# Last attention group: reordered sample path, output-projection jobs and first layer norm on the tensor, scalar and vector engines, with sample scores placed in another PSUM bank

A Trainium2 kernel in raw Bass, reviewed for correctness before it was run.

## The reference

~~~python
import jax, jax.numpy as jnp
from jax import lax
import numpy as np
D_MODEL = 1024
BATCH = 1
SEQ = 1024
DEPTH = 2
DEC_BATCH = 8
DEC_SEQ = 1
PAST_LEN = 1024
PAGE_SIZE = 128
N_MIXERS = 2
N_ATTN_LAYERS = (DEPTH + N_MIXERS - 1) // N_MIXERS
N_RET_LAYERS = DEPTH // N_MIXERS
ATTN_HEAD_DIM = 64
ATTN_HEADS = D_MODEL // ATTN_HEAD_DIM
ATTN_KV_HEADS = 4
WINDOW = 128
ROPE_THETA = 10000.0
RET_KEY_DIM = 256
RET_HEADS = D_MODEL // RET_KEY_DIM
RET_VALUE_DIM = 2 * RET_KEY_DIM
RET_CHUNK = 128
D_FF = 256 * ((8 * D_MODEL // 3 + 255) // 256)
CONV_WIDTH = 3
LN_EPS = 1e-5
GN_EPS = 1e-5
DEEPNORM_ALPHA = (2.0 * DEPTH) ** 0.25
DEEPNORM_BETA = (8.0 * DEPTH) ** -0.25
kernel_name = 'swa_sink_retention_convffn_step'
def layer_norm(x, g, b):
    xf = x.astype(jnp.float32)
    mu = jnp.mean(xf, axis=-1, keepdims=True)
    var = jnp.mean(jnp.square(xf - mu), axis=-1, keepdims=True)
    return ((xf - mu) * lax.rsqrt(var + LN_EPS) * g + b).astype(x.dtype)
def rope(x, pos):
    half = x.shape[-1] // 2
    inv_freq = ROPE_THETA ** (-jnp.arange(half, dtype=jnp.float32) / half)
    ang = pos.astype(jnp.float32)[:, None] * inv_freq[None, :]
    cos = jnp.cos(ang)[:, None, :]
    sin = jnp.sin(ang)[:, None, :]
    xf = x.astype(jnp.float32)
    x1, x2 = xf[..., :half], xf[..., half:]
    return jnp.concatenate([x1 * cos - x2 * sin, x2 * cos + x1 * sin], axis=-1).astype(x.dtype)
def retention_rotate(x, pos):
    d = x.shape[-1]
    angle = 1.0 / (10000.0 ** jnp.linspace(0.0, 1.0, d // 2, dtype=jnp.float32))
    ang = pos.astype(jnp.float32)[:, None] * angle[None, :]
    cos = jnp.cos(ang)[:, None, :]
    sin = jnp.sin(ang)[:, None, :]
    x1, x2 = x[..., 0::2], x[..., 1::2]
    return jnp.stack([x1 * cos - x2 * sin, x2 * cos + x1 * sin], axis=-1).reshape(x.shape)
def sink_attention(q, k, v, qpos, kpos, sinks):
    lead = q.shape[:-3]
    tq = q.shape[-3]
    group = ATTN_HEADS // ATTN_KV_HEADS
    qg = q.reshape(*lead, tq, ATTN_KV_HEADS, group, ATTN_HEAD_DIM)
    s = jnp.einsum('...qkgd,...skd->...kgqs', qg, k).astype(jnp.float32) * (ATTN_HEAD_DIM ** -0.5)
    rel = qpos[..., :, None] - kpos[..., None, :]
    valid = (kpos[..., None, :] >= 0) & (rel >= 0) & (rel <= WINDOW)
    s = jnp.where(valid[..., None, None, :, :], s, -jnp.inf)
    sink = sinks.astype(jnp.float32).reshape(ATTN_KV_HEADS, group, 1, 1)
    m = jnp.maximum(jnp.max(s, axis=-1, keepdims=True), sink)
    p = jnp.exp(s - m)
    w = p / (jnp.sum(p, axis=-1, keepdims=True) + jnp.exp(sink - m))
    o = jnp.einsum('...kgqs,...skd->...qkgd', w.astype(v.dtype), v)
    return o.reshape(*lead, tq, ATTN_HEADS, ATTN_HEAD_DIM)
def attn_project(x, w_qkv):
    b, t, _ = x.shape
    qkv = x @ w_qkv
    nq = ATTN_HEADS * ATTN_HEAD_DIM
    nkv = ATTN_KV_HEADS * ATTN_HEAD_DIM
    q = qkv[..., :nq].reshape(b, t, ATTN_HEADS, ATTN_HEAD_DIM)
    k = qkv[..., nq:nq + nkv].reshape(b, t, ATTN_KV_HEADS, ATTN_HEAD_DIM)
    v = qkv[..., nq + nkv:].reshape(b, t, ATTN_KV_HEADS, ATTN_HEAD_DIM)
    return q, k, v
def swa_prompt(x, w_qkv, sinks, w_o):
    b, t, _ = x.shape
    nb = t // WINDOW
    pos = jnp.arange(t)
    q, k, v = attn_project(x, w_qkv)
    q = rope(q, pos)
    k = rope(k, pos)
    def band(z):
        zb = z.reshape(b, nb, WINDOW, ATTN_KV_HEADS, ATTN_HEAD_DIM)
        prev = jnp.concatenate([jnp.zeros_like(zb[:, :1]), zb[:, :-1]], axis=1)
        return jnp.concatenate([prev, zb], axis=2)
    qb = q.reshape(b, nb, WINDOW, ATTN_HEADS, ATTN_HEAD_DIM)
    qpos = pos.reshape(nb, WINDOW)
    kpos = qpos[:, :1] - WINDOW + jnp.arange(2 * WINDOW)[None, :]
    o = sink_attention(qb, band(k), band(v), qpos, kpos, sinks)
    out = o.reshape(b, t, ATTN_HEADS * ATTN_HEAD_DIM) @ w_o
    return out, k[:, t - WINDOW:], v[:, t - WINDOW:]
def swa_sample(x, k_buf, v_buf, w_qkv, sinks, w_o):
    b, t, _ = x.shape
    pos = PAST_LEN + jnp.arange(t)
    q, k, v = attn_project(x, w_qkv)
    q = rope(q, pos)
    k = rope(k, pos)
    kc = jnp.concatenate([k_buf.astype(k.dtype), k], axis=1)
    vc = jnp.concatenate([v_buf.astype(v.dtype), v], axis=1)
    kpos = PAST_LEN - WINDOW + jnp.arange(WINDOW + t)
    o = sink_attention(q, kc, vc, pos, kpos, sinks)
    out = o.reshape(b, t, ATTN_HEADS * ATTN_HEAD_DIM) @ w_o
    return out, kc[:, t:], vc[:, t:]
def retention_chunkwise(q, k, v, s0, chunk):
    b, t, h, dk = q.shape
    dv = v.shape[-1]
    nc = t // chunk
    log_gamma = jnp.log(1.0 - 2.0 ** (-5.0 - jnp.arange(RET_HEADS, dtype=jnp.float32)))
    idx = jnp.arange(chunk, dtype=jnp.float32)
    rel = idx[:, None] - idx[None, :]
    decay_in = jnp.where(rel[None] >= 0, jnp.exp(log_gamma[:, None, None] * jnp.maximum(rel, 0.0)[None]), 0.0)
    q_decay = jnp.exp(log_gamma[None, :] * (idx[:, None] + 1.0))
    k_decay = jnp.exp(log_gamma[None, :] * (chunk - 1.0 - idx[:, None]))
    chunk_decay = jnp.exp(log_gamma * chunk)
    qc = jnp.moveaxis(q.reshape(b, nc, chunk, h, dk), 1, 0)
    kc = jnp.moveaxis(k.reshape(b, nc, chunk, h, dk), 1, 0)
    vc = jnp.moveaxis(v.reshape(b, nc, chunk, h, dv), 1, 0)
    def step(s, inp):
        qi, ki, vi = inp
        inner = jnp.einsum('bihd,bjhd->bhij', qi, ki) * decay_in
        o = jnp.einsum('bhij,bjhe->bihe', inner, vi)
        o = o + jnp.einsum('bihd,bhde->bihe', qi, s) * q_decay[None, :, :, None]
        s = s * chunk_decay[None, :, None, None] + jnp.einsum('bjhd,bjhe->bhde', ki * k_decay[None, :, :, None], vi)
        return s, o
    s_new, o = lax.scan(step, s0, (qc, kc, vc))
    return jnp.moveaxis(o, 0, 1).reshape(b, t, h, dv), s_new
def retention_mixer(x, s0, pos, chunk, w_in, w_o):
    b, t, _ = x.shape
    hcat = x @ w_in
    nqk = RET_HEADS * RET_KEY_DIM
    nv = RET_HEADS * RET_VALUE_DIM
    q = hcat[..., :nqk].reshape(b, t, RET_HEADS, RET_KEY_DIM).astype(jnp.float32)
    k = hcat[..., nqk:2 * nqk].reshape(b, t, RET_HEADS, RET_KEY_DIM).astype(jnp.float32)
    v = hcat[..., 2 * nqk:2 * nqk + nv].reshape(b, t, RET_HEADS, RET_VALUE_DIM).astype(jnp.float32)
    g = hcat[..., 2 * nqk + nv:].astype(jnp.float32)
    q = retention_rotate(q, pos)
    k = retention_rotate(k, pos) * (RET_KEY_DIM ** -0.5)
    o, s_new = retention_chunkwise(q, k, v, s0.astype(jnp.float32), chunk)
    mu = jnp.mean(o, axis=-1, keepdims=True)
    var = jnp.mean(jnp.square(o - mu), axis=-1, keepdims=True)
    o = ((o - mu) * lax.rsqrt(var + GN_EPS)).reshape(b, t, nv)
    out = (jax.nn.silu(g) * o).astype(x.dtype) @ w_o
    return out, s_new
def conv_ffn(x, buf, w_in, conv_w, conv_b, w_out):
    t = x.shape[1]
    u = x @ w_in
    a, g = u[..., :D_FF], u[..., D_FF:]
    ext = jnp.concatenate([buf.astype(a.dtype), a], axis=1)
    c = conv_b + ext[:, 0:t] * conv_w[0]
    for j in range(1, CONV_WIDTH):
        c = c + ext[:, j:j + t] * conv_w[j]
    h = jax.nn.silu(c) * g
    return h @ w_out, ext[:, t:]
def setup_inputs(seed: int = 0) -> dict:
    key = jax.random.key(seed)
    ks = jax.random.split(key, 20)
    def nrm(k, shape, scale):
        return jax.random.normal(k, shape, jnp.float32) * scale
    qkv_dim = (ATTN_HEADS + 2 * ATTN_KV_HEADS) * ATTN_HEAD_DIM
    ret_in_dim = 2 * RET_HEADS * RET_KEY_DIM + 2 * RET_HEADS * RET_VALUE_DIM
    return {
        'x_prompt': nrm(ks[0], (BATCH, SEQ, D_MODEL), 1.0),
        'x_sample': nrm(ks[1], (DEC_BATCH, DEC_SEQ, D_MODEL), 1.0),
        'cache_k_win': nrm(ks[2], (N_ATTN_LAYERS, DEC_BATCH, WINDOW, ATTN_KV_HEADS, ATTN_HEAD_DIM), 1.0),
        'cache_v_win': nrm(ks[3], (N_ATTN_LAYERS, DEC_BATCH, WINDOW, ATTN_KV_HEADS, ATTN_HEAD_DIM), 1.0),
        'state_ret': nrm(ks[4], (N_RET_LAYERS, DEC_BATCH, RET_HEADS, RET_KEY_DIM, RET_VALUE_DIM), 0.1),
        'state_conv': nrm(ks[5], (DEPTH, DEC_BATCH, CONV_WIDTH - 1, D_FF), 1.0),
        'attn_w_qkv': nrm(ks[6], (N_ATTN_LAYERS, D_MODEL, qkv_dim), D_MODEL ** -0.5),
        'attn_sinks': nrm(ks[7], (N_ATTN_LAYERS, ATTN_HEADS), 0.5),
        'attn_w_o': nrm(ks[8], (N_ATTN_LAYERS, ATTN_HEADS * ATTN_HEAD_DIM, D_MODEL), DEEPNORM_BETA * (ATTN_HEADS * ATTN_HEAD_DIM) ** -0.5),
        'ret_w_in': nrm(ks[9], (N_RET_LAYERS, D_MODEL, ret_in_dim), D_MODEL ** -0.5),
        'ret_w_o': nrm(ks[10], (N_RET_LAYERS, RET_HEADS * RET_VALUE_DIM, D_MODEL), DEEPNORM_BETA * (RET_HEADS * RET_VALUE_DIM) ** -0.5),
        'ffn_w_in': nrm(ks[11], (DEPTH, D_MODEL, 2 * D_FF), D_MODEL ** -0.5),
        'ffn_conv_w': nrm(ks[12], (DEPTH, CONV_WIDTH, D_FF), CONV_WIDTH ** -0.5),
        'ffn_conv_b': nrm(ks[13], (DEPTH, D_FF), 0.02),
        'ffn_w_out': nrm(ks[14], (DEPTH, D_FF, D_MODEL), DEEPNORM_BETA * D_FF ** -0.5),
        'ln_mix_g': 1.0 + nrm(ks[15], (DEPTH, D_MODEL), 0.02),
        'ln_mix_b': nrm(ks[16], (DEPTH, D_MODEL), 0.02),
        'ln_ffn_g': 1.0 + nrm(ks[17], (DEPTH, D_MODEL), 0.02),
        'ln_ffn_b': nrm(ks[18], (DEPTH, D_MODEL), 0.02),
    }
def reference(x_prompt, x_sample, cache_k_win, cache_v_win, state_ret, state_conv,
              attn_w_qkv, attn_sinks, attn_w_o, ret_w_in, ret_w_o,
              ffn_w_in, ffn_conv_w, ffn_conv_b, ffn_w_out,
              ln_mix_g, ln_mix_b, ln_ffn_g, ln_ffn_b):
    xp, xs = x_prompt, x_sample
    bp, tp = xp.shape[0], xp.shape[1]
    ts = xs.shape[1]
    pos_p = jnp.arange(tp)
    pos_s = PAST_LEN + jnp.arange(ts)
    kp_l, vp_l, ks_l, vs_l, rp_l, rs_l, cp_l, cs_l = [], [], [], [], [], [], [], []
    for i in range(DEPTH):
        j = i // N_MIXERS
        if i % N_MIXERS == 0:
            mp, kp, vp = swa_prompt(xp, attn_w_qkv[j], attn_sinks[j], attn_w_o[j])
            ms, ksm, vsm = swa_sample(xs, cache_k_win[j], cache_v_win[j], attn_w_qkv[j], attn_sinks[j], attn_w_o[j])
            kp_l.append(kp)
            vp_l.append(vp)
            ks_l.append(ksm)
            vs_l.append(vsm)
        else:
            s0 = jnp.zeros((bp, RET_HEADS, RET_KEY_DIM, RET_VALUE_DIM), jnp.float32)
            mp, rp = retention_mixer(xp, s0, pos_p, RET_CHUNK, ret_w_in[j], ret_w_o[j])
            ms, rs = retention_mixer(xs, state_ret[j], pos_s, ts, ret_w_in[j], ret_w_o[j])
            rp_l.append(rp)
            rs_l.append(rs)
        xp = layer_norm(DEEPNORM_ALPHA * xp + mp, ln_mix_g[i], ln_mix_b[i])
        xs = layer_norm(DEEPNORM_ALPHA * xs + ms, ln_mix_g[i], ln_mix_b[i])
        buf0 = jnp.zeros((bp, CONV_WIDTH - 1, D_FF), xp.dtype)
        fp, cp = conv_ffn(xp, buf0, ffn_w_in[i], ffn_conv_w[i], ffn_conv_b[i], ffn_w_out[i])
        fs, cs = conv_ffn(xs, state_conv[i], ffn_w_in[i], ffn_conv_w[i], ffn_conv_b[i], ffn_w_out[i])
        cp_l.append(cp)
        cs_l.append(cs)
        xp = layer_norm(DEEPNORM_ALPHA * xp + fp, ln_ffn_g[i], ln_ffn_b[i])
        xs = layer_norm(DEEPNORM_ALPHA * xs + fs, ln_ffn_g[i], ln_ffn_b[i])
    return (xp, xs,
            jnp.stack(kp_l), jnp.stack(vp_l), jnp.stack(rp_l), jnp.stack(cp_l),
            jnp.stack(ks_l), jnp.stack(vs_l), jnp.stack(rs_l), jnp.stack(cs_l))
_drawn_inputs = setup_inputs
def setup_inputs(seed=0):
    import zlib
    import numpy as np
    out = dict(_drawn_inputs(seed))
    spreads = {}
    factors = {'attn_sinks': 46.471, 'ffn_conv_b': 8.0}
    for name, (base, spread) in spreads.items():
        noise = np.random.default_rng([zlib.crc32(name.encode()), seed]).standard_normal(out[name].shape)
        drawn = base * np.exp(spread * noise) if base else spread * noise
        out[name] = __import__('jax').numpy.asarray(drawn.astype(out[name].dtype))
    for name, factor in factors.items():
        out[name] = (out[name] * factor).astype(out[name].dtype)
    return out
~~~

## The kernel before

This version passed the check below.

Parts that the change does not touch are left out, as marked.

~~~python
import math
import numpy as np
import concourse.bass as bass
from concourse import mybir
from contextlib import ExitStack
F32 = mybir.dt.float32
F32R = mybir.dt.float32r
ALU = mybir.AluOpType
ACT = mybir.ActivationFunctionType
AXX = mybir.AxisListType.X
P = 128
D = 1024
SEQ = 1024
NS = 8
TOK = SEQ + NS
KT = D // P
NCH = 3
CH = TOK // NCH
HD = 64
NG = 4
GH = 4
W = 128
NB = SEQ // W
RH = 4
RK = 256
RV = 512
FF = 2816
FT = FF // P
ALPHA = (2.0 * 2) ** 0.25
EPS = 1e-5
NEG = -1e30
LN_BIG = -3e38
SLAB = 1024
RAW = 3
NT = 12
BASE = 640
REGION = 165152
TOP = 229344
NI = RH * NB
BATCH = 2
TH = TOK // 2
TQ = TOK // 4
HALF = SLAB // 2
PAIRS_UP = FT - BATCH
H_PIECES = BATCH * NCH + PAIRS_UP
CONVS = 3 * H_PIECES
N_DOWN = 6
H_LOADS = N_DOWN * NCH
# ... lines 49 to 51 left out
UNIT_OF_PRODUCT = (0, 1, 3, 4, 2, 5, 6)
PRODUCT_OF_UNIT = (0, 1, 4, 2, 3, 5, 6)
SOURCE_OF_UNIT = ((0, 0), (0, 1), (1, 1), (1, 1), (0, 0), (0, 1), (1, 0))
SUM_OF_UNIT = (0, 0, 0, 1, 3, 4, 2)
PRODUCT_BANKS = ((0, 1, 3, 0, 2, 3, 0), (4, 5, 6, 4, 7, 6, 4))
# ... lines 57 to 96 left out
JOBS = job_order()
J = {key: n + 1 for n, key in enumerate(JOBS)}
# ... lines 99 to 144 left out
N_UNITS = len(UNITS)
U_LAST = N_UNITS - 4
# ... lines 147 to 153 left out
DUE = due_table()
UNIT_OF_SLAB = {}
RAW_END = {}
# ... lines 157 to 168 left out
LO_POOL, LO_NTH = lo_table()
# ... lines 170 to 183 left out
FFN_SEMS = {
# ... lines 185 to 190 left out
START = {name: count for name, (_, _, count) in FFN_SEMS.items()}
# ... lines 192 to 216 left out
EV = evac_table()
# ... lines 218 to 255 left out
BANK, BEFORE = bank_table()
PAIRS = [(key[1], key[2] // 2, key[3]) for key in JOBS if key[0] == "p" and key[2] in (1, 3)]
# ... lines 258 to 280 left out
FILL = fillers()
SEMS = ("w_mean raw_in0 raw_in1 raw_in2 hi_done lo_pool lo_done jobs x_in0 x_in1 x_in2 x_in3 c_in e_in g_in x_hi x_lo yadd "
# ... lines 283 to 285 left out
ATT_SEMS = ("table_in turn_in cache_in rope_t v_in v_fp qk back t_hi t_lo score shifted small small2 expd "
            "inv probs pt pt_in heads heads_hi heads_lo kv_out win_out s_sc s_scc "
            "s_tr s_mx s_ex s_p s_pt s_ptc s_o s_of s_oh s_ol dchain").split()
RET_SEMS = ("m_in dec_in cq0 cq1 cv cg0 cg1 turned q_hi q_lo v_hi v_lo k_hi k_lo inner inn i_hi i_lo kv state out_ "
# ... lines 290 to 297 left out
LAST_SPLIT = (3, 5)
SUM_TILES = 6
# ... lines 300 to 307 left out
PIECES = ((0, W), (W, 3 * W), (3 * W, 6 * W), (6 * W, TOK))
KR, VR = 3, 6
class Kit:
    pass
def build(nc, A):
    ctx = ExitStack()
    with ctx:
        K = Kit()
        K.A = A
        K.S = {n: ctx.enter_context(nc.semaphore(n)) for n in SEMS}
        K.T = {n: ctx.enter_context(nc.semaphore("a_" + n)) for n in ATT_SEMS}
        K.R = {n: ctx.enter_context(nc.semaphore("r_" + n)) for n in RET_SEMS}
        for name, (of, old, _) in FFN_SEMS.items():
            K.S[name] = (K.S if of == "S" else K.T)[old]
        K.bank = [ctx.enter_context(nc.psum_tensor(f"bank{n}", [P, 512], F32)) for n in range(8)]
# ... lines 323 to 387 left out
        K.a_qk = sb("a_qk", [P, 2, 384])
        K.a_prob = sb("a_prob", [P, 2, GH, 2 * W])
        K.a_st = sb("a_st", [P, 8, GH])
        K.a_pt = sb("a_pt", [P, 2, GH * W])
        K.a_oh = sb("a_oh", [P, 2, TOK], F32R)
        K.a_ol = sb("a_ol", [P, 2, TOK], F32R)
        K.a_sq = sb("a_sq", [P, 5, NS])
        K.a_kc = sb("a_kc", [P, NS // 2, W])
        K.a_vc = sb("a_vc", [P, NS, HD])
        K.a_ss = sb("a_ss", [P, 32])
        K.a_new = sb("a_new", [32, NS + 1])
        K.a_of = sb("a_of", [P, 2, NS])
        K.a_sp = sb("a_sp", [32, W + 1])
# ... lines 401 to 404 left out
        K.mask = sb("mask", [P, 3 * W])
        K.sinkb = sb("sinkb", [P, NG * GH])
        K.sinkc = sb("sinkc", [32, NG])
        K.same = sb("same", [32, NS])
        K.a_t1 = sb("a_t1", [P, 2, 320])
        K.a_t2 = sb("a_t2", [P, 2, 320])
        sb("a_gap", [P, 1536])
        K.a_sm = sb("a_sm", [P, GH, 2 * W])
        K.a_qh = sb("a_qh", [P, 256], F32R)
        K.a_ql = sb("a_ql", [P, 256], F32R)
# ... lines 415 to 500 left out
def h_place(K, b):
    return K.h0 if b == 0 else K.ha if b % 2 else K.hb
def h_staged(K, n):
    b = n // NCH
# ... lines 505 to 512 left out
def tensor_engine(pe, K):
# ... lines 514 to 539 left out
    def mean(u):
# ... lines 541 to 544 left out
        after(pe, S["n_cent"], u)
        pe.matmul(b[:, 0:CH], K.ones[:, :], K.ms[:, :], start=True, stop=True).then_inc(S["n_mean"], 1)
    def var(u):
        b = bank[ln_bank(u)[1]]
# ... lines 549 to 553 left out
    def last_var():
        b = bank[ln_bank(11)[0]]
        pe.wait_ge(S["n_cent"], 12)
        pe.wait_ge(S["n_sum"], 13)
        pe.matmul(b[:, 0:CH], K.ones[:, :], K.ms[:, :], start=True, stop=False)
        for ft in range(SUM_TILES, KT):
            pe.wait_ge(S["n_sq"], 12 + ft)
            mm = pe.matmul(b[:, 0:CH], K.ones[:, :], last_square(K, ft), start=False, stop=(ft == KT - 1))
        mm.then_inc(S["n_var"], 1)
    def attention(g):
        last = g == NG - 1
        def freed(g, b):
            q = max(q for q in range(24) if att_bank(g - 1, q) == b)
            name, value = EV["ao", g - 1, q]
            return S[name], value
        def project(b):
# ... lines 570 to 576 left out
            if b >= 2:
                pe.wait_ge(T["rope_t"], (NB + 1) * g + b - 1)
            if last and b == NB:
                pe.wait_ge(S["yadd"], 24 * g + 3)
            o = bank[b % 2][0:m, 0:384].rearrange("m (a n) -> m a n", a=3)
            t = slice(b * W, b * W + m)
# ... lines 583 to 587 left out
        def turn(b):
            m = P if b < NB else NS
            pe.wait_ge(T["qk"], 2 * (NB + 1) * g + 2 * b + 2)
            if b >= 1:
                pe.wait_ge(T["t_lo"], (2 * NB + 1) * g + 2 * b)
            elif g == 0:
                pe.wait_ge(S["c_in"], 16)
# ... lines 595 to 602 left out
        def scores(b):
            if b == 0 and g:
                pe.wait_ge(*freed(g, 3))
                pe.wait_ge(*freed(g, 4))
            pe.wait_ge(T["t_lo"], (2 * NB + 1) * g + 2 * b + 2)
            if b >= 1:
                pe.wait_ge(T["shifted"], GH * (NB * g + b))
            first = 0 if b else W
            for j in range(2):
                q = slice(W * j, W * j + W)
                passes = ((K.a_qh, K.a_kh), (K.a_qh, K.a_kl), (K.a_ql, K.a_kh))
                for n_pass, (qs, ks) in enumerate(passes):
                    for odd in range(2):
                        r = slice(HD * odd, HD * odd + HD)
                        blocks = ks[r, :].rearrange("p (c n) -> p c n", n=W)
                        keys = (blocks[:, 0:1, :] if b == 0 else blocks[:, 0:KR:KR - 1, :] if own_first(b)
                                else blocks[:, b % KR - 1:b % KR + 1, :])
                        out = bank[3 + odd][:, j * 256 + first:j * 256 + 256].rearrange("p (c n) -> p c n", n=W)
                        mm = pe.matmul(out, qs[r, q], keys, start=(n_pass == 0), stop=(n_pass == 2))
            mm.then_inc(T["score"], 1)
        def turn_probs(b):
            pe.wait_ge(T["probs"], NB * g + b + 1)
            if b >= 1:
                pe.wait_ge(T["pt_in"], NB * g + b)
            for t in range(0 if b else 1, 2):
                for h in range(GH):
                    for half in range(2):
                        r, at = slice(HD * half, HD * half + HD), HD * (GH * t + h)
                        mm = pe.transpose(bank[5 + half][:, at:at + HD], K.a_prob[r, b % 2, h, t * W:(t + 1) * W], ident[r, r])
            mm.then_inc(T["pt"], 1)
        def values(b):
            pe.wait_ge(T["pt_in"], NB * g + b + 1)
            if b >= 1:
                pe.wait_ge(T["heads_lo"], NB * g + b)
            first = 0 if b else 1
            for t in range(first, 2):
                for odd in range(2):
                    mm = pe.matmul(bank[7][HD * odd:HD * odd + HD, 0:2 * W], K.a_v[:, (b - t if own_first(b) else b - 1 + t) % VR, :],
                                   K.a_pt[:, t, :].rearrange("p (j h n) -> p j h n", j=2, h=2)[:, :, odd, :],
                                   start=(t == first), stop=(t == 1))
            mm.then_inc(T["heads"], 1)
        def sample_scores():
            pe.wait_ge(T["t_lo"], (2 * NB + 1) * (g + 1))
            pe.wait_ge(T["shifted"], GH * NB * (g + 1))
            pe.wait_ge(T["cache_in"], 32 * (g + 1))
            for i in range(NS // 2):
                for half in range(2):
                    r, b = slice(HD * half, HD * half + HD), NS // 2 * half + i
                    pe.matmul(bank[2 if half else 4][:, b:32:NS], K.a_kc[r, i, :], K.a_sq[r, 0:4, b], start=True, stop=True)
            pe.matmul(bank[4][0:32, 32:32 + NS], K.a_sq[0:HD, 0:4, :], K.a_sq[0:HD, 4, :], start=True, stop=True)\
                .then_inc(T["s_sc"], 1)
        def sample_turn():
            pe.wait_ge(T["s_scc"], 3 * g + 3)
            pe.transpose(bank[2][0:32, 0:W], K.a_ss[:, :], ident[:, :])
            pe.matmul(bank[2][0:32, W:W + 1], ident[0:32, 0:32], K.a_new[:, NS:NS + 1], start=True, stop=True)\
                .then_inc(T["s_tr"], 1)
        def sample_turn_probs():
            if g == 0:
                pe.wait_ge(T["table_in"], 16 * 5)
            pe.wait_ge(T["s_p"], g + 1)
            pe.wait_ge(T["pt_in"], NB * (g + 1))
            pe.transpose(bank[5][:, 0:32], K.a_sp[:, 0:W], ident[0:32, 0:32])
            pe.matmul(bank[6][0:NS, 0:32], K.same[:, :], K.a_dg[:, :], start=True, stop=True).then_inc(T["s_pt"], 1)
        def sample_values():
            pe.wait_ge(T["s_ptc"], 2 * g + 2)
            pe.matmul(bank[2][0:HD, 0:32], K.a_vs[:, :], K.a_pn[:, :], start=True, stop=False)
            for b in range(NS):
                mm = pe.matmul(bank[2][0:HD, b:32:NS], K.a_vc[:, b, :], K.a_spt[:, b:32:NS], start=False, stop=(b == NS - 1))
            mm.then_inc(T["s_o"], 1)
        def down(q0, q1):
            for q in range(q0, q1):
                ch, ft = divmod(q, KT)
                if q == 0:
                    wait_slab(pe, S, 5 * g + 3)
                    wait_slab(pe, S, 5 * g + 4)
                if ft == 0:
                    pe.wait_ge(T["heads_lo"], NB * g + min(NB, ((ch + 1) * CH - 1) // W + 1))
                if q == 2 * KT:
                    pe.wait_ge(T["s_ol"], g + 1)
                if last and q in (0, 1, 4):
                    pe.wait_ge(T["rope_t"], (NB + 1) * g + (NB + 1 if q == 4 else NB - 1 + q))
                if last and q == 10:
                    pe.wait_ge(S["n_cent"], 1)
                if att_before(g, q) is not None:
                    pe.wait_ge(S["yadd"], 24 * g + att_before(g, q) + 1)
                out = bank[att_bank(g, q)][:, 0:CH]
                c, f = columns(ch), slice(ft * P, (ft + 1) * P)
                accumulate(pe, out, [(wh[:, 3 + k, f], wl[:, 3 + k, f], K.a_oh[:, k, c], K.a_ol[:, k, c]) for k in range(2)])\
                    .then_inc(S["jobs"], 1)
        for t in range(NB + 1):
            project(t)
            if t >= 2:
                scores(t - 2)
            if t >= 1:
                turn(t - 1)
            if last and t == NB:
                down(4, 6)
            if t >= 4:
                values(t - 4)
            if t >= 3:
                turn_probs(t - 3)
            if last and t == NB - 1:
                down(0, 4)
        if last:
            down(6, 8)
            turn(NB)
            values(NB - 3)
            scores(NB - 1)
            turn_probs(NB - 2)
            down(8, 10)
            pe.wait_ge(T["shifted"], GH * NB * (g + 1))
            mean(0)
            sample_scores()
            values(NB - 2)
            down(10, 12)
            sample_turn()
            turn_probs(NB - 1)
            down(12, 14)
            var(0)
            values(NB - 1)
            sample_turn_probs()
            down(14, 16)
            sample_values()
            down(16, 20)
            mean(1)
            down(20, 24)
            return
        turn(NB)
        down(0, 4)
        values(NB - 3)
        scores(NB - 1)
        turn_probs(NB - 2)
        down(4, 8)
        sample_scores()
        values(NB - 2)
        turn_probs(NB - 1)
        sample_turn()
        down(8, 12)
        values(NB - 1)
        sample_turn_probs()
        down(12, 14)
        sample_values()
        down(14, 24)
    def ffn_up(L, t, kind, ch):
        s = (S_F0 if L == 0 else S_F1) + 2 * t + kind
        if ch == 0:
            wait_slab(pe, S, s)
        up_job(("up", L, t, kind, ch), s, ch)
# ... lines 751 to 1017 left out
def scalar_engine(act, K):
# ... lines 1019 to 1021 left out
    def split_hi(n):
# ... lines 1023 to 1038 left out
        i = n - U_LAST
        act.activation(K.sq[:, :, :].rearrange("p a n -> p (a n)")[:, 0:SLAB], source, ACT.Identity, scale=-1.0 / D,
                       accum_out=K.wm[:, i:i + 1]).then_inc(S["w_mean"], 1)
        act.wait_ge(S["w_mean"], i + 1)
# ... lines 1043 to 1050 left out
    def squares(u):
# ... lines 1052 to 1054 left out
        else:
            act.wait_ge(S["yadd"], EV["fin", 1, KT * (u % NCH) + KT - 1][1])
        after(act, S["n_var"], u)
        act.activation(K.sq[:, :, :], y[:, :, c], ACT.Square).then_inc(S["n_sq"], 1)
# ... lines 1059 to 1062 left out
    def normal(u, half, n0=0, n1=4):
        c, L = columns(u % NCH), u // NCH
        act.wait_ge(S["n_scaled"], 2 * u + half + 1)
        for k in range(4 * half + n0, 4 * half + n1):
            a = act.activation(y[:, k, c], y[:, k, c], ACT.Identity, bias=K.gbs[:, L, 1, k:k + 1], scale=K.gbs[:, L, 0, k:k + 1])
        if n1 == 4:
            a.then_inc(S["n_x"], 1)
# ... lines 1070 to 1072 left out
    def tile_square(ft):
        act.wait_ge(S["yadd"], EV["fin", 1, 2 * KT + ft][1])
        if ft == 0:
            act.wait_ge(S["keep"], 2 * FT)
# ... lines 1077 to 1084 left out
    def last_normal(half):
        c, _ = last_columns(half)
        for k in range(LAST_SPLIT[0] if half else KT):
            if k % 4 == 0:
                act.wait_ge(S["n_scaled"], 23 + 2 * half + k // 4)
            a = act.activation(y[:, k, c], y[:, k, c], ACT.Identity, bias=K.gbs[:, LN_1FFN, 1, k:k + 1],
                               scale=K.gbs[:, LN_1FFN, 0, k:k + 1])
        a.then_inc(S["n_x"], 1)
    def x_hi(n):
# ... lines 1094 to 1096 left out
    def attention(g):
        last = g == NG - 1
        def v_in(b):
            act.wait_ge(S["jobs"], J["qkv", g, b])
# ... lines 1101 to 1115 left out
        def exps(b):
# ... lines 1117 to 1119 left out
            after(act, T["inv"], NB * g + b)
            for h in range(GH):
                act.activation(K.a_prob[:, b % 2, h, k0:], K.a_sm[:, h, k0:], ACT.Exp, bias=K.a_st[:, 2, h:h + 1],
                               accum_out=K.a_st[:, 4, h:h + 1])
            act.activation(K.a_st[:, 5, :], K.a_st[:, 3, :], ACT.Exp).then_inc(T["expd"], 1)
        def pt_in(b):
            act.wait_ge(T["pt"], NB * g + b + 1)
            after(act, T["heads"], NB * g + b)
            first = 0 if b else 1
            for half in range(2):
                turned = K.a_pt[:, first:, :].rearrange("p t (h a n) -> p t h a n", h=GH, a=2)[:, :, :, half, :]
                a = act.activation(turned, bank[5 + half][:, GH * HD * first:].rearrange("p (t h n) -> p t h n", h=GH, n=HD),
                                   ACT.Copy)
            a.then_inc(T["pt_in"], 1)
        def heads_hi(b):
            act.wait_ge(T["heads"], NB * g + b + 1)
            if b == 0 and g:
                act.wait_ge(S["jobs"], J["ao", g - 1, 23])
            for h in range(2):
                r = slice(HD * h, HD * h + HD)
                a = act.activation(K.a_oh[r, :, b * W:(b + 1) * W],
                                   bank[7][r, 0:2 * W].rearrange("p (j n) -> p j n", j=2), ACT.Copy)
            a.then_inc(T["heads_hi"], 1)
        for t in range(NB + 2):
            if t <= NB:
# ... lines 1145 to 1147 left out
            if g == 0 and t == 4:
                split_next(2)
            if t >= 1:
                t_hi(t - 1)
            if t >= 4:
                heads_hi(t - 4)
            if last and t == NB + 1:
                pt_in(t - 3)
            if t >= 2:
                exps(t - 2)
            if t >= 3 and not (last and t == NB + 1):
                pt_in(t - 3)
        act.wait_ge(T["qk"], 2 * (NB + 1) * (g + 1))
        act.wait_ge(T["v_fp"], 2 * g + 2)
        act.dma_start(A["kwin_p"][:, g, :], K.a_qk[:, 1, 256:320]).then_inc(T["kv_out"], 16)
        act.dma_start(A["vwin_p"][:, g, :], K.a_vf[:, :]).then_inc(T["kv_out"], 16)
        act.dma_start(A["kwin_s"][:, W - 1, g, :], K.a_qk[0:NS, 0, 256:320]).then_inc(T["kv_out"], 16)
        act.dma_start(A["vwin_s"][:, W - 1, g, :], K.a_vs[:, :]).then_inc(T["kv_out"], 16)
        def sample_exp():
            act.wait_ge(T["s_mx"], 3 * g + 3)
            act.activation(K.a_sp[:, :], bank[2][0:32, 0:W + 1], ACT.Exp, bias=K.a_sst[:, 2:3], scale=HD ** -0.5,
                           accum_out=K.a_sst[:, 4:5])
            act.activation(K.a_sst[:, 5:6], K.a_sst[:, 3:4], ACT.Exp).then_inc(T["s_ex"], 1)
        if last:
            act.wait_ge(T["expd"], NB * (g + 1))
            squares(0)
            heads_hi(NB - 2)
            sample_exp()
            act.activation(K.warm[:, :], K.eps[:, :], ACT.Sqrt)
            act.wait_ge(S["g_in"], 64)
            pt_in(NB - 1)
            root(0)
            split_next(2)
            heads_hi(NB - 1)
            normal(0, 0)
            normal(0, 1)
            split_next(2)
        else:
            split_next(1)
            heads_hi(NB - 2)
            pt_in(NB - 1)
            split_next(1)
            sample_exp()
            heads_hi(NB - 1)
            split_next(1)
            act.wait_ge(S["jobs"], J["ao", g, 23])
            split_next(2)
    def a_in(L, t, ch):
        act.wait_ge(S["jobs"], J["up", L, t, 0, ch])
        if ch == 0:
            after(act, S["keep"], L * FT + t - 1)
        act.activation(K.ab[:, t % 2, 2 + ch * CH:2 + (ch + 1) * CH], bank[BANK["up", L, t, 0, ch]][:, 0:CH], ACT.Copy)\
            .then_inc(S["a_in"], 1)
    def silu(L, t, ch):
        i = up_piece(t, ch)
        act.wait_ge(S["conv"], CONVS * L + 3 * i + 3)
        v = K.cv[:, i % 3, :]
        act.activation(v, v, ACT.Silu).then_inc(S["silu"], 1)
# ... lines 1206 to 1208 left out
    def copied(L, t, sub, n):
# ... lines 1210 to 1214 left out
        if n == 2 and sub == 0:
            act.wait_ge(S[f"hp{t % 2}"], START[f"hp{t % 2}"] + 16 * (L * PAIRS_UP // 2 + (t - BATCH) // 2))
        first, second = sub * TQ, TH + sub * TQ
        out = (K.ab[:, t % 2, 2 + first:2 + first + TQ] if n == 0 else K.g[t % 2][:, second:second + TQ] if n == 2
               else K.ab[:, t % 2, 2 + second:2 + second + TQ] if n == 3 else K.g[t % 2][:, first:first + TQ])
        act.activation(out, bank[PRODUCT_BANKS[sub][n]][:, 0:TQ], ACT.Copy).then_inc(S[f"copied{sub}"], 1)
    def xt_hi(L, n):
# ... lines 1222 to 1363 left out
    def values_hi(i):
# ... lines 1365 to 1369 left out
        act.activation(K.vh[:, :], bank[3][:, :], ACT.Copy).then_inc(R["v_hi"], 1)
        act.activation(K.kdh[:, :], bank[4][:, 0:RK], ACT.Copy, scale=K.dec[:, h % 2, W:W + 1]).then_inc(R["k_hi"], 1)
    def queries_hi(i):
        act.wait_ge(R[f"cq{i % 2}"], 16 * (i // 2) + 16)
# ... lines 1374 to 1390 left out
    def decay(i):
        h = i // NB
        act.wait_ge(R[f"st_in{i % 2}"], 16 * (i // 2) + 16)
        act.activation(K.s0[:, i % 2, :, :], K.s0[:, i % 2, :, :], ACT.Copy, scale=K.dec[:, h % 2, W + 4:W + 5])\
            .then_inc(R["decay"], 1)
    def sample_rows(h):
# ... lines 1397 to 1504 left out
def vector_engine(dve, K):
# ... lines 1506 to 1526 left out
    def add(key):
# ... lines 1528 to 1532 left out
        if kind == "ao" and key[1] == 0 or kind == "dn" and key[2] == 0 or kind == "o" and key[1] == 0:
            dve.scalar_tensor_tensor(t, t, ALPHA, bank[b][:, 0:CH], ALU.mult, ALU.add).then_inc(S["yadd"], 1)
        else:
            dve.tensor_tensor(t, bank[b][:, 0:CH], t, ALU.add).then_inc(S["yadd"], 1)
    def every(t):
        return t.rearrange("p (a n) -> p a n", a=1).to_broadcast([P, KT, CH])
# ... lines 1539 to 1548 left out
    def inverse_root(u):
        b = bank[ln_bank(u)[1]]
        dve.wait_ge(S["n_std"], u + 1)
        dve.reciprocal(b[:, 0:CH], b[:, 0:CH]).then_inc(S["n_inv"], 1)
    def scale(u, halves=range(2)):
        b, c = bank[ln_bank(u)[1]], columns(u % NCH)
        dve.wait_ge(S["n_inv"], u + 1)
        for half in halves:
            k = slice(4 * half, 4 * half + 4)
            dve.tensor_tensor(y[:, k, c], y[:, k, c], b[:, 0:CH].rearrange("p (a n) -> p a n", a=1).to_broadcast([P, 4, CH]),
                              ALU.mult).then_inc(S["n_scaled"], 1)
    def normal_lo(u, halves=range(2)):
        c = columns(u % NCH)
        for half in halves:
# ... lines 1563 to 1569 left out
    def attention(g):
        last = g == NG - 1
        def rope(b):
            m = P if b < NB else NS
# ... lines 1574 to 1585 left out
            dve.scalar_tensor_tensor(a2[:, :, 0, :], src[:, :, 1, :], -1.0, sn.to_broadcast([m, 5, 32]),
                                     ALU.mult, ALU.mult).then_inc(T["rope_t"], 1)
        def t_lo(b):
            if b < NB:
                dve.wait_ge(T["t_hi"], 2 * (NB * g + b) + 2)
                dve.tensor_tensor(K.a_ql[:, :], bank[2][:, 0:256], K.a_qh[:, :].bitcast(F32), ALU.subtract).then_inc(T["t_lo"], 1)
                kk = slice(b % KR * W, (b % KR + 1) * W)
                dve.tensor_tensor(K.a_kl[:, kk], bank[2][:, 256:384], K.a_kh[:, kk].bitcast(F32), ALU.subtract)\
                   .then_inc(T["t_lo"], 1)
            else:
                dve.wait_ge(T["back"], (NB + 1) * (g + 1))
                for half in range(2):
                    a = dve.tensor_copy(K.a_sq[HD * half:HD * half + HD, :, :],
                                        bank[2][0:HD, 0:5 * NS].rearrange("p (a n) -> p a n", a=5))
                a.then_inc(T["t_lo"], 1)
        def shift(b):
            dve.wait_ge(T["score"], NB * g + b + 1)
# ... lines 1603 to 1607 left out
            st = K.a_st
            for h in range(GH):
                dve.tensor_tensor_reduce(out=K.a_sm[:, h, k0:], in0=bank[3 + h % 2][:, (h // 2) * 256 + k0:(h // 2) * 256 + 256],
                                         in1=K.mask[:, m0 + k0:m0 + 2 * W], scale=HD ** -0.5, scalar=LN_BIG, op0=ALU.add,
                                         op1=ALU.max, accum_out=st[:, 0, h:h + 1]).then_inc(T["shifted"], 1)
            dve.wait_ge(T["shifted"], GH * (NB * g + b + 1))
            sk = K.sinkb[:, g * GH:(g + 1) * GH]
            dve.tensor_tensor(st[:, 1, :], st[:, 0, :], sk, ALU.max).then_inc(T["small"], 1)
            dve.wait_ge(T["small"], 3 * (NB * g + b) + 1)
            dve.tensor_scalar(st[:, 2, :], st[:, 1, :], -1.0, None, ALU.mult).then_inc(T["small"], 1)
            dve.tensor_tensor(st[:, 3, :], sk, st[:, 1, :], ALU.subtract).then_inc(T["small"], 1)
        def inverse(b):
            dve.wait_ge(T["expd"], NB * g + b + 1)
            after(dve, T["probs"], NB * g + b)
            dve.tensor_tensor(K.a_st[:, 6, :], K.a_st[:, 4, :], K.a_st[:, 5, :], ALU.add).then_inc(T["small2"], 1)
            dve.wait_ge(T["small2"], NB * g + b + 1)
            dve.reciprocal(K.a_st[:, 7, :], K.a_st[:, 6, :]).then_inc(T["inv"], 1)
        def heads_lo(b):
            dve.wait_ge(T["heads_hi"], NB * g + b + 1)
            for h in range(2):
                r = slice(HD * h, HD * h + HD)
                a = dve.tensor_tensor(K.a_ol[r, :, b * W:(b + 1) * W],
                                      bank[7][r, 0:2 * W].rearrange("p (j n) -> p j n", j=2),
                                      K.a_oh[r, :, b * W:(b + 1) * W].bitcast(F32), ALU.subtract)
            a.then_inc(T["heads_lo"], 1)
        def sample_copy():
            dve.wait_ge(T["s_sc"], g + 1)
            for half in range(2):
                hb = slice(NS // 2 * half, NS // 2 * half + NS // 2)
                a = dve.tensor_copy(K.a_ss[:, :].rearrange("p (h b) -> p h b", b=NS)[:, :, hb],
                                    bank[2 if half else 4][:, 0:32].rearrange("p (h b) -> p h b", b=NS)[:, :, hb])
            a.then_inc(T["s_scc"], 1)
            dve.tensor_tensor(K.a_new[:, 0:NS], bank[4][0:32, 32:32 + NS], K.same[:, :], ALU.mult).then_inc(T["s_scc"], 1)
            dve.wait_ge(T["s_scc"], 3 * g + 2)
            dve.reduce_sum(K.a_new[:, NS:NS + 1], K.a_new[:, 0:NS], AXX).then_inc(T["s_scc"], 1)
        def sample_shift():
            sst, skc = K.a_sst, K.sinkc[:, g:g + 1]
            dve.wait_ge(T["s_tr"], g + 1)
            dve.reduce_max(sst[:, 0:1], bank[2][0:32, 0:W + 1], AXX).then_inc(T["dchain"], 1)
            dve.wait_ge(T["dchain"], 4 * g + 1)
            dve.tensor_scalar(sst[:, 1:2], sst[:, 0:1], HD ** -0.5, skc, ALU.mult, ALU.max).then_inc(T["s_mx"], 1)
            dve.wait_ge(T["s_mx"], 3 * g + 1)
            dve.tensor_scalar(sst[:, 2:3], sst[:, 1:2], -1.0, None, ALU.mult).then_inc(T["s_mx"], 1)
            dve.tensor_tensor(sst[:, 3:4], skc, sst[:, 1:2], ALU.subtract).then_inc(T["s_mx"], 1)
        def sample_probs():
            sst = K.a_sst
            dve.wait_ge(T["s_ex"], g + 1)
            dve.tensor_tensor(sst[:, 6:7], sst[:, 4:5], sst[:, 5:6], ALU.add).then_inc(T["dchain"], 1)
            dve.wait_ge(T["dchain"], 4 * g + 2)
            dve.reciprocal(sst[:, 7:8], sst[:, 6:7]).then_inc(T["dchain"], 1)
            dve.wait_ge(T["dchain"], 4 * g + 3)
            dve.tensor_scalar(K.a_sp[:, :], K.a_sp[:, :], sst[:, 7:8], None, ALU.mult).then_inc(T["dchain"], 1)
            dve.wait_ge(T["dchain"], 4 * g + 4)
            dve.tensor_scalar(K.a_dg[:, :], ident[0:32, 0:32], K.a_sp[:, W:W + 1], None, ALU.mult).then_inc(T["s_p"], 1)
        def sample_probs_copy():
            dve.wait_ge(T["s_pt"], g + 1)
            dve.tensor_copy(K.a_spt[:, :], bank[5][:, 0:32]).then_inc(T["s_ptc"], 1)
# ... lines 1665 to 1671 left out
        def sample_heads():
            dve.wait_ge(T["s_o"], g + 1)
            for h in range(2):
                dve.tensor_copy(K.a_of[HD * h:HD * h + HD, :, :],
                                bank[2][0:HD, 0:32].rearrange("p (j h b) -> p h j b", j=2, h=2)[:, h, :, :]).then_inc(T["s_of"], 1)
        def add_y(q0, q1):
            for q in range(q0, q1):
                add(("ao", g, q))
        for t in range(NB + 1):
            if t >= 3:
                inverse(t - 3)
            rope(t)
            if t >= 2:
                shift(t - 2)
            if t >= 1:
                t_lo(t - 1)
            if g == 0 and t < 2:
                x_lo(2 + t)
            if g == 0 and t in (4, 5):
                split_lo(t - 1)
            if last and t == NB:
                add_y(4, 6)
            if t >= 4:
                heads_lo(t - 4)
            if last and t == NB - 1:
                add_y(0, 4)
        if last:
            inverse(NB - 2)
            add_y(6, 8)
            t_lo(NB)
            heads_lo(NB - 3)
            shift(NB - 1)
            centre(0)
            inverse(NB - 1)
            add_y(8, 10)
            sample_copy()
            sample_shift()
            sum2(0)
            add_y(10, 12)
            heads_lo(NB - 2)
            sample_probs()
            inverse_root(0)
            add_y(12, 13)
            sample_probs_copy()
            scale(0, (0,))
            heads_lo(NB - 1)
            add_y(13, 16)
            sample_heads()
            sample_heads_split()
            scale(0, (1,))
            add_y(16, 18)
            normal_lo(0, (0,))
            add_y(18, 20)
            normal_lo(0, (1,))
            add_y(20, 22)
            centre(1)
            add_y(22, 24)
            sum2(1)
            return
        t_lo(NB)
        add_y(0, 2)
        inverse(NB - 2)
        add_y(2, 4)
        heads_lo(NB - 3)
        shift(NB - 1)
        add_y(4, 6)
        inverse(NB - 1)
        add_y(6, 8)
        sample_copy()
        heads_lo(NB - 2)
        sample_shift()
        add_y(8, 10)
        sample_probs()
        add_y(10, 12)
        heads_lo(NB - 1)
        sample_probs_copy()
        add_y(12, 14)
        sample_heads()
        sample_heads_split()
        add_y(14, 24)
    def tap(t, q):
        return K.taps[:, 4 * t + q:4 * t + q + 1]
    def conv(L, t, ch):
# ... lines 1755 to 1761 left out
        if i >= 3:
            dve.wait_ge(S[f"hb{i % 3}"], START[f"hb{i % 3}"] + 16 * (2 * L + 1))
        x = dve.tensor_scalar(v[:, 0:m], a[:, c0:c0 + m], tap(t, 0), tap(t, 3), ALU.mult, ALU.add)
        if m < CH:
# ... lines 1766 to 1782 left out
    def combine(L, t, sub, n):
        m = 4 * pair_index(L, t)
        first, second = sub * TQ, TH + sub * TQ
        x = bank[PRODUCT_BANKS[sub][(1, 2, 0, 0)[n]]][:, 0:TQ]
        at = (first, second, second, first)[n]
        out = K.ab[:, t % 2, 2 + at:2 + at + TQ] if n < 2 else K.g[t % 2][:, at:at + TQ]
        dve.wait_ge(S["jobs"], J["sp", L, t, sub, (1, 5, 6, 6)[n]])
        dve.wait_ge(S[f"copied{sub}"], START[f"copied{sub}"] + m + (1, 3, 2, 4)[n])
        dve.tensor_tensor(out, x, out, ALU.add if n < 3 else ALU.subtract).then_inc(S[f"comb{sub}"], 1)
    def pair_conv(L, t, step):
        n = CONVS * L + 3 * pair_piece(t)
        a, v, m = K.ab[:, t % 2, :], K.v, SEQ
        if step == 0:
            for sub in range(2):
                dve.wait_ge(S[f"comb{sub}"], START[f"comb{sub}"] + 4 * pair_index(L, t) + 2)
            if t == BATCH:
                for i in range(3):
                    dve.wait_ge(S[f"hb{i}"], START[f"hb{i}"] + 32 * (L + 1))
            dve.tensor_scalar(v[:, 0:m], a[:, 0:m], tap(t, 0), tap(t, 3), ALU.mult, ALU.add)
            dve.tensor_scalar(v[:, m:TOK], K.past[:, t, 0, :], tap(t, 0), tap(t, 3), ALU.mult, ALU.add).then_inc(S["conv"], 1)
# ... lines 1803 to 1888 left out
    def ffn(L, u):
# ... lines 1890 to 1892 left out
        inverse_root(u + 1)
        scale(u + 1)
        centre(u + 2)
        if L == 1:
            conv(L, 0, 0)
        normal_lo(u + 1, (0,))
        sum2(u + 2)
        conv(L, 1, 0)
        normal_lo(u + 1, (1,))
        inverse_root(u + 2)
        scale(u + 2, (0,))
        gate(L, 0, 0)
        scale(u + 2, (1,))
        gate(L, 1, 0)
        conv(L, 0, 1)
        normal_lo(u + 2, (0,))
        xt_raw(L, 0)
        normal_lo(u + 2, (1,))
        gate(L, 0, 1)
        xt_raw(L, 1)
# ... lines 1913 to 1952 left out
    def last_chunks(key, u):
# ... lines 1954 to 1961 left out
        inverse_root(u)
        scale(u)
        add(key(KT + 7))
        add(key(2 * KT))
        add(key(2 * KT + 1))
        if u < 9:
            normal_lo(u, (0,))
        centre(u + 1)
        if u < 9:
            normal_lo(u, (1,))
        for ft in range(2, KT):
            add(key(2 * KT + ft))
# ... lines 1974 to 1988 left out
    def ret_batch(u):
        jobs = ret_jobs(0)
        dve.wait_ge(S["p_in"], 32)
        inverse_root(u + 1)
        scale(u + 1)
        centre(u + 2)
        normal_lo(u + 1)
# ... lines 1996 to 2200 left out
def pool_engine(pool, K):
    S, T, R = K.S, K.T, K.R
# ... lines 2203 to 2252 left out
    def sums(key, u, ch, f0, f1):
        c = columns(ch)
        for ft in range(f0, f1):
            i = (KT - 1) * (u + ch) + ft
            pool.wait_ge(S["yadd"], EV[key(KT * ch + ft)][1])
            if ft == 1:
                after(pool, S["n_mean"], u + ch)
# ... lines 2260 to 2363 left out
def sync_engine(sp, K):
    A, S, T, R = K.A, K.S, K.T, K.R
# ... lines 2366 to 2381 left out
    def piece_out(L, t, ch):
        i = up_piece(t, ch)
        sp.wait_ge(S["gate"], H_PIECES * L + i + 1)
        sp.dma_start(A["scr_h"][L * FT + t][:, columns(ch)], K.cv[:, i % 3, :]).then_inc(S[f"hb{i % 3}"], 16)
    def pair_out(L, t):
        sp.wait_ge(S["gate"], H_PIECES * L + pair_piece(t) + 1)
        sp.dma_start(A["scr_h"][L * FT + t], K.g[t % 2][:, :]).then_inc(S[f"hp{t % 2}"], 16)
    def h_in(L, n):
        b, ch = divmod(n, NCH)
        t0, t1 = down_tiles(b)
        if b == 0:
            for i in range(3):
                sp.wait_ge(S[f"hb{i}"], START[f"hb{i}"] + 32 * (L + 1))
        else:
            for e in range(2):
# ... lines 2397 to 2425 left out
    def caches(g):
        after(sp, T["s_o"], g)
        kcg = A["kcache"][g]
        sp.dma_start(K.a_kc[:, :, :], kcg).then_inc(T["cache_in"], 16)
        sp.dma_start(K.a_vc[:, :, :], A["vcache"][g]).then_inc(T["cache_in"], 16)
    def chunk(h, part, n):
        return A["scr"][NT * h + 4 * part:NT * h + 4 * part + 4].rearrange("a p n -> p a n")[:, :, n * W:(n + 1) * W]
    def queries(i):
# ... lines 2434 to 2439 left out
        sp.dma_start(K.cxq[:, i % 2, :, :], chunk(h, 0, n)).then_inc(R[f"cq{i % 2}"], 16)
    def values(i):
        h, n = divmod(i, NB)
        if n == 0:
# ... lines 2444 to 2601 left out
def tables():
# ... lines 2603 to 2629 left out
    return {
# ... lines 2631 to 2633 left out
        "same": np.tile(eye, (GH, 1)),
        "m8": np.repeat(eye[None], P, axis=0),
    }
def kernel(**inputs):
# ... lines 2638 to 2707 left out
    A = {n: nc.dram_tensor("in_" + n, v.shape, F32, kind="ExternalInput").ap() for n, v in ins.items()}
    A |= {n: nc.dram_tensor("out_" + n, s, F32, kind="ExternalOutput").ap() for n, s in outs.items()}
    A["scr"] = nc.dram_tensor("scratch_qkvg", (12 * RH, P, TOK), F32, kind="Internal").ap()
    A["scr_h"] = nc.dram_tensor("scratch_h", (2 * FT, P, TOK), F32, kind="Internal").ap()
    A["scr_v"] = nc.dram_tensor("scratch_rows", (RH, NS, RV), F32, kind="Internal").ap()
    A["scr_oh"] = nc.dram_tensor("scratch_heads_hi", (16, P, TOK), F32, kind="Internal").ap()
    A["scr_ol"] = nc.dram_tensor("scratch_heads_lo", (16, P, TOK), F32, kind="Internal").ap()
# ... lines 2715 to 2728 left out
~~~

## The change

In the last head group, the decode-sample attention should start sooner so that it no longer delays the tail of the output projection and the first layer norm. One half of the sample scores moves from bank 4 to bank 0. The scores then wait for the projection result in bank 0 to be added, not for the last prompt scores to be shifted. The tensor, scalar and vector queues are re-sequenced to match: the sample chain is issued earlier, and the projection jobs and layer-norm steps fill the gaps behind it.

~~~diff
--- before.py
+++ after.py
@@ -641,16 +641,20 @@
                                    K.a_pt[:, t, :].rearrange("p (j h n) -> p j h n", j=2, h=2)[:, :, odd, :],
                                    start=(t == first), stop=(t == 1))
             mm.then_inc(T["heads"], 1)
         def sample_scores():
+            first = 0 if last else 4
             pe.wait_ge(T["t_lo"], (2 * NB + 1) * (g + 1))
-            pe.wait_ge(T["shifted"], GH * NB * (g + 1))
+            if last:
+                pe.wait_ge(S["yadd"], 24 * g + 7)
+            else:
+                pe.wait_ge(T["shifted"], GH * NB * (g + 1))
             pe.wait_ge(T["cache_in"], 32 * (g + 1))
             for i in range(NS // 2):
                 for half in range(2):
                     r, b = slice(HD * half, HD * half + HD), NS // 2 * half + i
-                    pe.matmul(bank[2 if half else 4][:, b:32:NS], K.a_kc[r, i, :], K.a_sq[r, 0:4, b], start=True, stop=True)
-            pe.matmul(bank[4][0:32, 32:32 + NS], K.a_sq[0:HD, 0:4, :], K.a_sq[0:HD, 4, :], start=True, stop=True)\
+                    pe.matmul(bank[2 if half else first][:, b:32:NS], K.a_kc[r, i, :], K.a_sq[r, 0:4, b], start=True, stop=True)
+            pe.matmul(bank[first][0:32, 32:32 + NS], K.a_sq[0:HD, 0:4, :], K.a_sq[0:HD, 4, :], start=True, stop=True)\
                 .then_inc(T["s_sc"], 1)
         def sample_turn():
             pe.wait_ge(T["s_scc"], 3 * g + 3)
             pe.transpose(bank[2][0:32, 0:W], K.a_ss[:, :], ident[:, :])
@@ -708,23 +712,22 @@
             turn(NB)
             values(NB - 3)
             scores(NB - 1)
             turn_probs(NB - 2)
-            down(8, 10)
+            sample_scores()
+            values(NB - 2)
             pe.wait_ge(T["shifted"], GH * NB * (g + 1))
             mean(0)
-            sample_scores()
-            values(NB - 2)
-            down(10, 12)
             sample_turn()
+            down(8, 12)
             turn_probs(NB - 1)
-            down(12, 14)
+            down(12, 13)
+            values(NB - 1)
             var(0)
-            values(NB - 1)
             sample_turn_probs()
-            down(14, 16)
+            down(13, 14)
             sample_values()
-            down(16, 20)
+            down(14, 20)
             mean(1)
             down(20, 24)
             return
         turn(NB)
@@ -1168,18 +1171,18 @@
             act.activation(K.a_sp[:, :], bank[2][0:32, 0:W + 1], ACT.Exp, bias=K.a_sst[:, 2:3], scale=HD ** -0.5,
                            accum_out=K.a_sst[:, 4:5])
             act.activation(K.a_sst[:, 5:6], K.a_sst[:, 3:4], ACT.Exp).then_inc(T["s_ex"], 1)
         if last:
+            heads_hi(NB - 2)
             act.wait_ge(T["expd"], NB * (g + 1))
             squares(0)
-            heads_hi(NB - 2)
             sample_exp()
+            pt_in(NB - 1)
             act.activation(K.warm[:, :], K.eps[:, :], ACT.Sqrt)
             act.wait_ge(S["g_in"], 64)
-            pt_in(NB - 1)
+            heads_hi(NB - 1)
             root(0)
             split_next(2)
-            heads_hi(NB - 1)
             normal(0, 0)
             normal(0, 1)
             split_next(2)
         else:
@@ -1631,14 +1634,15 @@
                                       K.a_oh[r, :, b * W:(b + 1) * W].bitcast(F32), ALU.subtract)
             a.then_inc(T["heads_lo"], 1)
         def sample_copy():
             dve.wait_ge(T["s_sc"], g + 1)
+            first = 0 if last else 4
             for half in range(2):
                 hb = slice(NS // 2 * half, NS // 2 * half + NS // 2)
                 a = dve.tensor_copy(K.a_ss[:, :].rearrange("p (h b) -> p h b", b=NS)[:, :, hb],
-                                    bank[2 if half else 4][:, 0:32].rearrange("p (h b) -> p h b", b=NS)[:, :, hb])
+                                    bank[2 if half else first][:, 0:32].rearrange("p (h b) -> p h b", b=NS)[:, :, hb])
             a.then_inc(T["s_scc"], 1)
-            dve.tensor_tensor(K.a_new[:, 0:NS], bank[4][0:32, 32:32 + NS], K.same[:, :], ALU.mult).then_inc(T["s_scc"], 1)
+            dve.tensor_tensor(K.a_new[:, 0:NS], bank[first][0:32, 32:32 + NS], K.same[:, :], ALU.mult).then_inc(T["s_scc"], 1)
             dve.wait_ge(T["s_scc"], 3 * g + 2)
             dve.reduce_sum(K.a_new[:, NS:NS + 1], K.a_new[:, 0:NS], AXX).then_inc(T["s_scc"], 1)
         def sample_shift():
             sst, skc = K.a_sst, K.sinkc[:, g:g + 1]
@@ -1696,35 +1700,34 @@
             if last and t == NB - 1:
                 add_y(0, 4)
         if last:
             inverse(NB - 2)
+            t_lo(NB)
             add_y(6, 8)
-            t_lo(NB)
             heads_lo(NB - 3)
             shift(NB - 1)
+            sample_copy()
             centre(0)
+            sample_shift()
             inverse(NB - 1)
             add_y(8, 10)
-            sample_copy()
-            sample_shift()
+            heads_lo(NB - 2)
             sum2(0)
+            sample_probs()
             add_y(10, 12)
-            heads_lo(NB - 2)
-            sample_probs()
+            sample_probs_copy()
+            heads_lo(NB - 1)
             inverse_root(0)
-            add_y(12, 13)
-            sample_probs_copy()
-            scale(0, (0,))
-            heads_lo(NB - 1)
-            add_y(13, 16)
             sample_heads()
             sample_heads_split()
+            scale(0, (0,))
+            add_y(12, 14)
             scale(0, (1,))
+            add_y(14, 16)
+            normal_lo(0, (0,))
             add_y(16, 18)
-            normal_lo(0, (0,))
-            add_y(18, 20)
             normal_lo(0, (1,))
-            add_y(20, 22)
+            add_y(18, 22)
             centre(1)
             add_y(22, 24)
             sum2(1)
             return
~~~

## The check

The check is the build for the chip, then a run in the instruction-level simulator with its race detector on. The run must end, and the outputs must be finite and agree with the reference within bounds. The ways it can end:

A. it passes
B. a data race: two accesses to the same memory (SBUF, PSUM or DRAM) that nothing orders, a PSUM bank conflict among them
C. a semaphore race: a wait that different increments can meet, or an increment or clear that is not ordered with a wait and can change what the wait sees
D. deadlock or hang: instructions wait on each other for ever, whether the build finds the cycle, the simulator stops, or the run times out
E. NaN or inf turns up in an output or on the way
F. wrong values: finite, but they differ from the reference by more than the check allows
G. a read of memory that was never written or still holds another tile's data, or an access out of bounds
H. the build refuses the kernel: no space, an operand or instruction that the hardware rules do not allow, or a check of the builder such as low-precision accumulation
I. the chip stops the program with an error

## The review, before the run

All numbers are for g = 3, the only group whose order changes. For the other groups `first` is 4 and the `shifted` wait stays.

**Bank 0, the new sharing.**
- Bank 0 takes the even early jobs, with `project(8)` between q=2 and q=4. `project(8)` waits `24 * g + 3`, so q=2 lives there. q=4 waits for the rope of block 8, so it follows in the same bank.
- With this alternation q=6 is the last job in bank 0 before the scores, and q=7 is in bank 1. `pe.wait_ge(S["yadd"], 24 * g + 7)` is therefore exactly "q=6 has been added".
- `att_bank` is not shown. This reading is the least certain link.
- The next writer of bank 0 is a job in `down(8, 12)`, issued after `sample_turn`. That waits `s_scc` 3g+3, which follows every vector read in `sample_copy`.

**Row tiles.** The score halves use rows 0–63 and 64–127, and they write banks 0 and 2. The final small matmul uses rows 0–63 in bank 0. Here two row tiles do not share a bank; the Trainium skill's "PSUM — Partial Sum Buffer" rules out their accessing one at the same time.

**Banks 3 and 4.**
- The old order allows only bank 3 for the mean, which is also why q=10 waits `n_cent` 1. The variance fits bank 4.
- Dropping `shifted` from `sample_scores` is safe, because the explicit wait for `GH * NB * (g + 1)` still precedes `mean(0)` and `var(0)`.

**Bank 2.** The chain is `turn(8)`, `t_lo(8)`, scores, `sample_copy`, `sample_turn`, shift and exp, then `sample_values`. It is linked by `back`, `t_lo`, `s_sc`, `s_scc`, `s_tr`, `s_mx`, `s_ex`, `s_p`, `s_pt` and `s_ptc`.

**Banks 5, 6 and 7.**
- `turn_probs(7)` waits `pt_in(6)`, and `sample_turn_probs` waits `pt_in` for all blocks.
- `values(7)` waits `heads_lo(6)`.

**Deadlock, walked across the queues.**
- The vector engine now runs `t_lo(8)` before `add_y(6, 8)`. It needs `turn(8)`, which follows `down(6, 8)`. Jobs 6 and 7 need only adds 4 and 5, already done, so no cycle forms.
- `sample_copy` needs scores that wait on add 6 and `t_lo(8)`; both are earlier in the vector queue.
- `centre(0)` needs `mean(0)`, behind `values(6)`. That needs `pt_in(6)` and `heads_lo(5)`, both available.
- `sample_shift` now precedes `inverse(7)`. It needs only `sample_turn`, which does not depend on the probabilities of block 7.
- In `down(8, 12)`, the old order would have hung had q=11 reused the bank of q=10. Its predecessor is at most 9, and `add_y(8, 10)` comes in time.
- Jobs 12 and 13 are issued before `sample_values`, yet added only after `sample_heads`. That would hang if q=13 reused the bank of q=12. The old code issued both before `var(0)` and added q=12 only after `inverse_root(0)`, so it would already have hung. Both predecessors are at most 11, and `add_y(10, 12)` precedes `sample_probs_copy`.
- On the scalar engine, `heads_hi(6)`, `squares(0)`, `sample_exp`, `pt_in(7)`, `heads_hi(7)`, `root(0)` each wait on work that does not need a later entry. `heads_lo(7)` precedes `inverse_root(0)`, matching `heads_hi(7)` before `root(0)`.
- The first `split_next(2)` moves after `heads_hi(7)`. Nothing on the path to `values(7)` needs it.

**Counts.** Each semaphore gets the same number of increments in the same order. `dchain` still goes shift then probs, `n_scaled` half 0 then half 1, and `yadd` by q.

**Overwrites in SBUF.** `squares(0)` keeps its `expd` wait and now runs later. `pt_in(7)` still waits on the heads of block 6. Job q=8 waits for six blocks of `heads_lo`, and q=16 for all eight and `s_ol`.

**Shapes and numerics.** Only the bank index, the wait in `sample_scores` and the issue order change. Both sides use the same `first`, and the same columns are written and read.

**Least trust:** the unseen bank table behind the threshold 7, and the unseen Pool order, which must produce the rotated sample rows before it waits on adds 6 and 7.

Chances: A 87%, B 5%, C 1%, D 4%, E 0.5%, F 1.5%, G 0.5%, H 0.4%, I 0.1%.

Forecast: A

## The result

The version passed the check. It also gave the right result on a Trainium2 chip.

## Which parts matter

Each of these was run through the same check:

- the change without its part at lines 651 to 652 (from `pe.matmul(bank[2 if half else 4][:, b:32:NS], K.a_kc[r, i, :], K.a_sq[`) of the kernel before: failed with a data race ("PsumBankConflict: PSUM bank conflict (core 0): PE WRITE(bank4) and the earlier PE WRITE(bank4) both use PSUM bank 4, partitions 0-31, and nothing orders them: the earlier instruction is PE instruction #2470 and engine PE is only synchronized with PE instructions through #2454. PSUM collision: two Tensor Engine matmuls from different row tiles (stationary operands at SBUF partitions 64 and 0, tiling mode 64x128) write the same PSUM bank quadrant (partitions 0-127 and 0-127) without ordering. The PE array runs different row tiles of one tiling mode concurr")
- the change without its part at lines 1638 to 1726 (from `bank[2 if half else 4][:, 0:32].rearrange("p (h b) -> p h b", b=NS)[:,`) of the kernel before: deadlocked ("DeadlockException: Deadlock detected! / simulate(): machine quiescent with 26 timeline(s) still parked — deadlock: /   core 0 I-23665: parked on DeviceAcquire { device: Engine { engine: Activation, component: WAIT_STAGE }, role: OTHER, parts: DeviceParts { mask: 65535, mode: 0 } }")

## Why

**Bank 4 and the dropped wait.** For g = 3, `sample_scores` no longer waits for `shifted`.

In the old code that wait, which stood once before `mean(0)` and again in `sample_scores`, kept the sample matmuls off bank 4 until `shift(7)` had read it. It also ordered the tensor engine against itself. `scores(NB - 1)` writes `bank[3 + odd]`, so odd = 1 writes bank 4 from rows 64–127. The old sample matmuls of half 0 wrote bank 4 from rows 0–63. The vector engine's `shift(7)` waits on `score`, so a tensor engine that had waited for `shifted` had its own scores behind it.

In the run without lines 651 to 652 the tensor engine keeps bank 4 but has the new wait, while the vector engine already reads bank 0. It fails with two tensor writes to bank 4, "from different row tiles (stationary operands at SBUF partitions 64 and 0".

The numbers fit if each matmul counts once. After `turn(NB)` come the 4 matmuls of `values(5)` and the 12 of `scores(7)`. That is 16, and 2470 − 2454 = 16. The `t_lo` wait covers `turn(NB)` and nothing later, and the last matmul of `scores(7)` is odd = 1, in bank 4.

So the move to `bank[first]` with `first` = 0 is what permits the earlier start.

**Bank 0 before the scores.** `project(8)` uses `bank[b % 2]`, bank 0, and waits `24 * g + 3`, which is q=2 added. q=4 waits for the rope of block 8. These waits fit even early jobs in bank 0, so `pe.wait_ge(S["yadd"], 24 * g + 7)` (79) would mean q=6 has been read. A threshold one lower could let the scores overwrite q=6 (not run). `att_bank` itself is left out.

**Bank 0 after the scores.** If a later job reuses bank 0, a `yadd` wait for q=6 is already met and does not protect the sample scores. What protects them is the order: `sample_turn` waits `3 * g + 3` on `s_scc`, and `down(8, 12)` follows it. The third increment of a group comes from `reduce_sum`, behind both vector reads of bank 0. Moving a bank-0 job ahead of `sample_turn` would lose that order (not run).

**Bank 2.** The `t_lo` count is 17 per group, 68 at the end. That puts `t_lo(NB)`, the vector read of `turn(NB)`'s output, before the new writes.

**Queue order.** The tensor queue now has `sample_turn` before `down(8, 12)`, so the vector queue must have `sample_copy` before `add_y(8, 10)`. It does.

The run without lines 1638 to 1726 restores the bank 4 reads of `sample_copy` and the old vector order, where `add_y(8, 10)` stands before `sample_copy`. The vector engine then waits for job 8. The tensor engine stands at `sample_turn`, ahead of job 8, waiting for `s_scc`. The increment of `s_scc` stands behind `add_y(8, 10)`. Neither moves.

The part of the report shown has one of 26 parked timelines, I-23665, parked on the Activation engine's `WAIT_STAGE`. That fits a scalar queue held at `sample_exp`, which waits for `s_mx` from `sample_shift`, also behind the stuck add, but the report does not say which line I-23665 is.

**Jobs 8 to 16.** q=8 needs `heads_lo` for six blocks (687 // 128 + 1), so `heads_lo(5)`, which precedes `sample_copy`. q=10 waits for `n_cent` 1, by its name the increment of `centre(0)`, earlier in the vector queue. Jobs 12 and 13 are issued before `sample_values` and added after `sample_heads`. The vector engine has added through q=11 by then. The old order would already have hung if q=13 had needed q=12 added. q=16 waits for all eight blocks and for `s_ol`, produced before `scale(0, (0,))`.

**What is not settled.** The two failing runs do not isolate the new scalar-engine order, the value 7, or any single step of the vector sequence. The bank tables and the Pool order are left out, so it is the pass and the chip run that vouch for them.

## On a chip

The version gave the right result on a Trainium2 chip, which is more than a simulator pass alone shows. By the Trainium skill's "PSUM — Partial Sum Buffer", the hardware neither arbitrates nor stalls on a bank collision but raises an error, and matmuls of one or two columns from two row tiles into one bank and quadrant gave wrong sums without one. One good chip run therefore supports the bank ordering, while the waits and the race detector are what argue for it at other timings.

## The review in hindsight

The forecast was right. Two steps decided it. One was reading `24 * g + 7` against the `24 * g + 3` of `project(8)`. The other was walking the queues, which found that the vector work behind the scores of `sample_copy` is earlier in its queue, and placed `s_scc` ahead of `down(8, 12)`.

One gap remains. The review called dropping `shifted` safe because the wait still precedes `mean(0)` and `var(0)`. It checked row tiles only inside `sample_scores`. The old wait also separated `scores(7)` (rows 64–127, bank 4) from the sample matmuls (rows 0–63, bank 4). The run without the bank move fails exactly there. `bank[3 + odd]` with `r = slice(HD * odd, HD * odd + HD)` shows it.

The review also did not say that `sample_copy` ahead of `add_y(8, 10)` is compulsory, which follows from the two queues and which the second run, with the whole old vector order, agrees with.

## What to carry to other kernels

When a wait on another engine is removed, list what it ordered on the waiting engine itself, as well as the data it named. Here it kept two tensor-engine row tiles apart in one PSUM bank, and the removal went together with moving the output to another bank and waiting for that bank's last result to be read. When jobs move behind a wait in one queue, check that the queue which satisfies that wait does not ask for those jobs first; reordering one of two such queues alone can deadlock, as the run with the old vector order did here.
